# Two-layer transformer with dilated attention, gated convolution and Strassen-style feed-forward

A Trainium2 kernel in Tile, and a series of changes to it. Each change is traced through the code, then its result is given.

Each of two layers normalises its input, runs gated convolution units and three dilated attention groups, projects the result back onto `x`, and ends in a squared-Relu feed-forward whose products follow a Strassen-like list, `PRODUCTS` or `LAST`. TensorE multiplies operands that are split into a high and a low float32r part, with three matmuls per product accumulating in PSUM. ScalarE and VectorE drain the PSUM pairs, form the splits and update `x` in place, while DMAs stream weights and caches. Working tiles rotate through tagged slots, such as `act` (6), `big` (3), `out` (2), `xh` and `xl` (8 each), and the PSUM tags `pa` and `pb` (2 each). Tracked reads and writes, the first-write order of each tag and `tc.issue_after` edges order the work.

## The inputs

The reference program's inputs, by name, type and shape:

~~~text
x_prompt: float32 [1, 1024, 1024]
x_sample: float32 [8, 1, 1024]
cache_kv_w128: float32 [2, 8, 2, 128, 4, 64]
cache_kv_w512: float32 [2, 8, 2, 512, 4, 64]
cache_kv_w2048: float32 [2, 8, 2, 2048, 4, 64]
state_conv: float32 [2, 8, 30, 768]
w_in: float32 [2, 1024, 3840]
w_o: float32 [2, 1024, 1024]
conv_w: float32 [2, 31, 768]
conv_b: float32 [2, 768]
conv_ln_g: float32 [2, 768]
conv_ln_b: float32 [2, 768]
norm_mix: float32 [2, 1024]
norm_ffn: float32 [2, 1024]
w_up: float32 [2, 1024, 4096]
w_down: float32 [2, 4096, 1024]
norm_final: float32 [1024]
~~~

## The kernel

This version passes the check below. Parts that the changes do not touch are left out, as marked.

~~~python
from contextlib import ExitStack, contextmanager, nullcontext
import concourse.bass as bass
import concourse.tile as tile
from concourse import mybir
from concourse._compat import with_exitstack
F32 = mybir.dt.float32
F32R = mybir.dt.float32r
AF = mybir.ActivationFunctionType
ALU = mybir.AluOpType
AX = mybir.AxisListType
PSUM = bass.MemoryType.PSUM
DRAM = bass.MemoryType.DRAM
P = 128
D = 1024
KD = D // P
SEQ = 1024
NB = 8
TOK = SEQ + NB
DEPTH = 2
HD = 64
GROUPS = ((128, 1), (512, 4), (2048, 16))
CD = 768
NCT = CD // P
CW = 31
DFF = 4096
FCH = 512
ASCALE = HD ** -0.5
BANKS = {'mm': 2, 'sc': 2, 'tr': 2, 'pv': 1, 'ln': 1}
CONV_LATER = 1300
RAW = 3
VB = 9
QB = 3
PIECE_SOON = 2000
NORM_LATER = 0
QCHUNKS = ((0, 512), (512, 256), (768, 264))
CHUNKS = ((0, 384), (384, 384), (768, 264))
NORM_ROUNDS = tuple((c,) for c in CHUNKS)
LN_ROUNDS = (CHUNKS,)
TH = TOK // 2
TQ = TH // 2
HALVES = ((0, TH), (TH, TH))
QUARTERS = tuple((TQ * i, TQ) for i in range(4))
PRODUCTS = (("a12", "b21"), ("a11", "b11"), ("s2", "t2"), ("s1", "t1"), ("s3", "t3"), ("s4", "b22"), ("a22", "t4"))
LAST = (("a11", "b11"), ("s2", "t2"), ("s1", "t1"), ("s3", "t3"), ("s4", "b22"), ("a22", "t4"), ("a12", "b21"))
GROUP_SOON = 420
SUMS_SOON = 200
LAST_SOON = 900
GATE_SOON = 300
SCORES_LATER = 600
STEPS = (('g', 0), ('v', 2), ('g', 1), ('g', 2), ('qk', 2, 0), ('at', 2, 0), ('qk', 2, 1), ('at', 2, 1), ('g', 3), ('v', 1), ('g', 4), ('qk', 1, 0), ('at', 1, 0), ('g', 5), ('qk', 0, 0), ('qk', 1, 1), ('ln',), ('at', 1, 1), ('v', 0), ('at', 0, 0), ('qk', 0, 1), ('mg', 0), ('sv',), ('at', 0, 1), ('mg', 1))
UNITS = tuple(s for s in STEPS if s[0] in ("g", "v", "qk"))
# ... lines 52 to 57 left out
NPIECE = len(UNITS) * 4 + 16 + (DFF // FCH) * 16
# ... lines 59 to 79 left out
):
    nc = tc.nc
    const = ctx.enter_context(tc.tile_pool(name="const", bufs=1))
    wp = ctx.enter_context(tc.tile_pool(name="wp", bufs=1))
    xs = ctx.enter_context(tc.tile_pool(name="xs", bufs=1))
    tp = ctx.enter_context(tc.tile_pool(name="tp", bufs=1))
    dp = ctx.enter_context(tc.tile_pool(name="dp", bufs=1, space=DRAM))
    state = {"piece": 0, "next": 0, "bank": 0, "norm": 1, "lent": []}
    def open_banks(name):
        state["scope"] = ExitStack()
        state["ps"] = state["scope"].enter_context(tc.tile_pool(name=name, bufs=1, space=PSUM, reuse_waits="tile"))
        for tag in ("sc", "mm", "tr", "pv", "ln"):
            bank(tag, f"first_{tag}{name}")
    def ps_mm(name):
        if state["lent"]:
            return bank(state["lent"].pop(0), name)
        return bank("mm", name)
    def bank(tag, name):
        return state["ps"].tile([P, 512], F32, tag=tag, name=name, bufs=BANKS[tag])
    open_banks("ps0")
    banks = ("mm", "sc", "tr", "mm", "sc", "tr", "pv")
    def ps_any(name):
        state["bank"] += 1
        return bank(banks[state["bank"] % 7], name)
    def ps_x(name):
        return bank("ln", name)
    def ps_n(name):
        state["norm"] += 1
        return bank(("ln", "tr")[state["norm"] % 2], name)
    def ps_s(name):
        return state["ps"].tile([P, 2, 256], F32, tag="sc", name=name, bufs=2)
    def ps_t(name):
        return state["ps"].tile([P, 4, P], F32, tag="tr", name=name, bufs=2)
    def ps_o(name):
        return state["ps"].tile([P, 4, P], F32, tag="pv", name=name, bufs=1)
    NC_L = 34
    prm = const.tile([P, DEPTH * NC_L + 8], F32, name="prm")
    nc.scalar.dma_start(prm, cols)
    ones = const.tile([P, P], F32, name="ones")
    nc.vector.memset(ones, 1.0)
    eps_of = {}
    for eps in (1e-6, 1e-5):
        e = eps_of[eps] = const.tile([P, 1], F32, name=f"eps{len(eps_of)}")
        nc.vector.memset(e, eps)
    half_eps = const.tile([P, 1], F32, name="half_eps")
    nc.vector.memset(half_eps, -0.5e-6)
    first_table = const.tile([P, 1], F32, name="first_table")
    nc.scalar.activation(first_table, ones[:, 0:1], AF.Abs_reciprocal_sqrt)
    spread = const.tile([P, 4, P], F32, name="spread")
# ... lines 129 to 132 left out
    @contextmanager
    def later(off):
        tc.cur_priority += off
        yield
        tc.cur_priority -= off
    def next_piece():
        with later(-min(PIECE_SOON, tc.cur_priority)):
            return piece()
    def load_piece(i, pool, tag, bufs):
        n = state["piece"]
        state["piece"] = n + 1
        raw = pool.tile([P, 2, 256], F32, tag=tag, name=f"raw{i}", bufs=bufs)
# ... lines 145 to 150 left out
    def split_piece(raw, name):
        hi = wp.tile([P, 2, 256], F32R, tag="whi", name=f"whi{name}", bufs=5)
        lo = wp.tile([P, 2, 256], F32R, tag="wlo", name=f"wlo{name}", bufs=5)
# ... lines 154 to 156 left out
    def piece():
        i = state["next"]
        state["next"] = i + 1
        return piece_at(i)
    def piece_at(i):
        return split_piece(load_piece(i, wp, "raw", RAW), i)
# ... lines 163 to 187 left out
        def __init__(self):
            self.last = None
        def __call__(self, emit):
            with tc.issue_after(self.last.ins) if self.last else nullcontext():
                self.last = emit()
    def prow(l, what, j):
        base = {"mix": 0, "ffn": 8, "cb": 16, "lg": 22, "lb": 28}[what]
        return prm[:, NC_L * l + base + j:NC_L * l + base + j + 1]
    def big(name, dt=F32):
        return tp.tile([P, TOK], dt, tag="big", name=name, bufs=3)
    def act(k, name):
        return tp.tile([P, TOK], F32, tag="act", name=name, bufs=NCT) if k < NCT else big(name)
    def spare(name):
        return tp.tile([P, TOK], F32, tag="out", name=name, bufs=2)
    def norm_split(xk, gcol, nm, by_chunks=False):
        xh, xl, acc = [], [], None
        for k in range(KD):
            x = xk(k)
            h = xs.tile([P, TOK], F32R, tag="xh", name=f"xh{nm}_{k}", bufs=8)
            lo = xs.tile([P, TOK], F32R, tag="xl", name=f"xl{nm}_{k}", bufs=8)
# ... lines 208 to 212 left out
            if acc is None:
                acc = tp.tile([P, TOK], F32, tag="acc", name=f"acc{nm}", bufs=1)
# ... lines 215 to 223 left out
    def newton(y, v, t):
        nc.vector.scalar_tensor_tensor(t, y, -0.5, y, op0=ALU.mult, op1=ALU.mult)
        nc.vector.tensor_tensor(t, t, v, op=ALU.mult)
        nc.vector.scalar_tensor_tensor(y, t, 1.5, y, op0=ALU.add, op1=ALU.mult)
    def rstd_from(acc, n, eps, nm, tmp, rounds, bank_of=ps_x, more=()):
# ... lines 229 to 231 left out
        for chunks in rounds:
# ... lines 233 to 247 left out
            for (lo, w), a in zip(chunks, at):
# ... lines 249 to 252 left out
                nc.scalar.activation(acc[:, lo:lo + w], b[:, :w], AF.Copy)
    def quarter_sums(p, sq, first=True, last=True):
        m = TH // 4
        for q in range(4):
            state["sum"] = nc.tensor.matmul(p[32 * q:32 * q + 32, 0:m], ones[:, 0:32], sq[:, m * q:m * q + m], start=first, stop=last,
                                            tile_position=(0, 32 * q), skip_group_check=True)
    def rstd_sums(acc, a, nm, p, more=()):
        parts = (acc[:, a:a + TH], *more)
        for i, sq in enumerate(parts):
            quarter_sums(p, sq, i == 0, i == len(parts) - 1)
        return power(p, f"{nm}{a}")
# ... lines 264 to 284 left out
    def layer(l, x_dram, xin, last):
        nm = f"L{l}"
        xh, xl, rstd, norm_rest = xin
        with ExitStack() as pa:
            ap_ = pa.enter_context(tc.tile_pool(name=f"A{l}", bufs=1, reuse_waits="tile"))
            rc = ap_.tile([P, 3, 8], F32, tag="rc", name=f"rc{nm}")
            rcs = ap_.tile([NB, 1], F32, tag="rcs", name=f"rcs{nm}")
            def columns():
                rd = dp.tile([TOK], F32, tag="rd", name=f"rd{nm}", bufs=1)
# ... lines 294 to 303 left out
            mask = ap_.tile([P, 256], F32, tag="mask", name=f"mask{nm}")
            mask2 = ap_.tile([P, P], F32, tag="mask2", name=f"mask2{nm}")
            trig = ap_.tile([P, 3, 8, 2, 16], F32, tag="trig", name=f"trig{nm}")
# ... lines 307 to 316 left out
            srow = ap_.tile([P, 3, 32], F32, tag="srow", name=f"srow{nm}")
            snew = ap_.tile([NB, 4, 3], F32, tag="snew", name=f"snew{nm}")
            def utmp(name):
                return ap_.tile([P, CW - 1 + SEQ], F32, tag="u", name=name, bufs=2)[:, 0:TOK]
            def fir(l, j, u, c):
                hw = SEQ // 2
                bx = ap_.tile([P, 2, hw + 16], F32, tag="bx", name=f"bx{nm}_{j}", bufs=1)
# ... lines 324 to 329 left out
                for (dst, taps, src, tap), bs in zip(runs, (prow(l, "cb", j), None, cb2[:, l, j:j + 1])):
                    if bs is None:
                        nc.scalar.activation(dst, src(0), AF.Copy, scale=tap(0))
                    else:
                        nc.scalar.activation(dst, src(0), AF.Identity, scale=tap(0), bias=bs)
                    for m in range(1, taps):
                        nc.vector.scalar_tensor_tensor(dst, src(m), tap(m), dst, op0=ALU.mult, op1=ALU.add)
                nc.vector.tensor_tensor(c[:, hw:SEQ], c[:, hw:SEQ], c[:, 0:hw], op=ALU.subtract)
                nc.vector.tensor_tensor(c[:, hw:SEQ], c[:, hw:SEQ], b[:, 1:hw + 1], op=ALU.subtract)
                nc.vector.tensor_tensor(c[:, 0:hw], c[:, 0:hw], b[:, 0:hw], op=ALU.add)
                return bx
            def glu(j, pieces):
                gt = big(f"gt{nm}_{j}")
                u = ap_.tile([P, CW - 1 + SEQ], F32, tag="u", name=f"u{nm}_{j}", bufs=2)
                us = ap_.tile([P, NB, CW], F32, tag="us", name=f"us{nm}_{j}", bufs=1)
                nc.sync.dma_start(us[:, :, 0:CW - 1], stateT[l, j])
                nc.gpsimd.memset(u[:, 0:CW - 1], 0.0)
                for f, chunks in ((1, QUARTERS[2:]), (0, QUARTERS[2:]), (1, QUARTERS[:2]), (0, QUARTERS[:2])) if norm_rest and j == 0 \
                        else ((1, CHUNKS), (0, CHUNKS)):
                    ps = []
                    if chunks[0] == QUARTERS[0] and f == 1:
                        norm_rest[0]()
                    for lo, w in chunks:
# ... lines 353 to 399 left out
            def sample_rows(zz, g, o):
# ... lines 401 to 403 left out
                z = ap_.tile([NB, 256], F32, tag="zs", name=f"zs{nm}_{g}{o}", bufs=1)
                nc.scalar.activation(z, t[:NB, 0:2, :].rearrange("p a b -> p (a b)"), AF.Copy, scale=rcs)
                return z
            def kv_out(g, n, kv, h0, nh, src):
                o = kvp[g][l, kv, :, h0:h0 + nh, :].rearrange("t h d -> t (h d)")
                if g == 0:
# ... lines 410 to 416 left out
            def v_unit(g, pieces):
                zz = [proj(pieces, g, f, f"zv{nm}_{g}{f}") for f in range(2)]
                vt[g] = []
                for n0 in range(0, 8, 2):
# ... lines 421 to 424 left out
                    for i in range(2):
                        n = n0 + i
                        v = ap_.tile([P, 256], F32, tag="v", name=f"v{nm}_{g}{n}", bufs=VB)
# ... lines 428 to 432 left out
                vdram[g] = dp.tile([NB, 256], F32, tag=f"vd{g}", name=f"vd{nm}_{g}", bufs=1)
# ... lines 434 to 439 left out
            def spread_q(p, zq):
                for b0 in range(0, NB, 4):
                    kc = ap_.tile([P, 4, P], F32, tag="kvc", name=f"kq{nm}_{p}{b0}", bufs=2)
                    nc.sync.dma_start(kc, caches[0][l, b0:b0 + 4, 0, :, 2 * p:2 * p + 2, :].rearrange("b i h d -> i b (h d)"))
                    dq = ap_.tile([P, 4, P], F32, tag="pT", name=f"dq{nm}_{p}{b0}", bufs=2)[:NB]
# ... lines 445 to 452 left out
            def qk_unit(g, p, pieces):
                zz = [proj(pieces, g, f, f"zk{nm}_{g}{p}{f}") for f in range(2)]
                z = sample_rows(zz, g, 256 * p)
                tmp = ap_.tile([NB, 1, 4, 16], F32, tag="rts", name=f"rts{nm}_{g}{p}")
# ... lines 457 to 463 left out
                else:
                    if p == 0:
                        qdram[g] = dp.tile([NB, 256], F32, tag=f"qd{g}", name=f"qd{nm}_{g}", bufs=1)
                    nc.gpsimd.dma_start(qdram[g][:, P * p:P * p + P], z[:, 0:P])
                prod = ap_.tile([NB, P], F32, tag="rtmp", name=f"prod{nm}_{g}{p}", bufs=2)
# ... lines 469 to 471 left out
                kT = ap_.tile([P, 8, P], F32, tag="kT", name=f"kT{nm}_{g}{p}", bufs=2)
                qT = []
                for half in range(2):
                    tq, tk = ps_t(f"tq{nm}_{g}{p}{half}"), ps_t(f"tk{nm}_{g}{p}{half}")
                    for two in range(2):
                        n0 = 4 * half + 2 * two
                        st = ap_.tile([P, 2, 256], F32, tag="st", name=f"st{nm}_{g}{p}{n0}", bufs=2)
# ... lines 479 to 485 left out
                        tmp = ap_.tile([P, 2, 4, 16], F32, tag="rtmp", name=f"rt{nm}_{g}{p}{n0}", bufs=2)
# ... lines 487 to 493 left out
                    q = ap_.tile([P, 4, P], F32, tag="qT", name=f"qT{nm}_{g}{p}{half}", bufs=QB)
# ... lines 495 to 498 left out
            def attend(g, p, qT, kT):
                if g not in stat:
                    stat[g] = ap_.tile([P, 8, 8], F32, tag="stat", name=f"stat{nm}_{g}", bufs=2)
                o_t = spare(f"O{nm}_{g}{p}")
                O = o_t[:, 0:SEQ]
                for half in range(2):
                    po = ps_o(f"po{nm}_{g}{p}{half}")
                    for n0 in range(4 * half, 4 * half + 4, 2):
# ... lines 507 to 517 left out
                        for i, (n, blocks, w) in enumerate(tiles):
                            sm = ap_.tile([P, 2, 256], F32, tag="sm", name=f"sm{nm}_{g}{p}{n}", bufs=2)
# ... lines 520 to 528 left out
                        for sm, (n, blocks, w) in zip(sms, tiles):
# ... lines 530 to 534 left out
                            pT = ap_.tile([P, 4, P], F32, tag="pT", name=f"pT{nm}_{g}{p}{n}", bufs=2)
# ... lines 536 to 550 left out
                if g > 0:
                    od = dp.tile([P, SEQ], F32, tag=f"od{g}{p}", name=f"od{nm}_{g}{p}", bufs=1)
# ... lines 553 to 556 left out
            def group_end(g):
                if g > 0:
                    sd = dp.tile([SEQ, 8], F32, tag=f"sd{g}", name=f"sd{nm}_{g}", bufs=1)
# ... lines 560 to 566 left out
            def sample_scores(g):
                dil = GROUPS[g][1]
                for b in range(0, NB, 2):
                    kc = ap_.tile([P, 2, 256], F32, tag="kvc", name=f"kc{nm}_{g}{b}", bufs=2)
                    qb = ap_.tile([P, 2, 256], F32, tag="kvc", name=f"qb{nm}_{g}{b}", bufs=2)
                    nc.sync.dma_start(kc, caches[g][l, b:b + 2, 0].rearrange("b (i s) h d -> i s b (h d)", s=dil)[:, 0])
                    nc.gpsimd.dma_start(qb.rearrange("p b d -> p (b d)"),
                                        qdram[g][b:b + 2, :].rearrange("b d -> (b d)").unsqueeze(0).to_broadcast([P, 512]))
                    with later(SCORES_LATER):
                        nc.vector.tensor_tensor(kc, kc, qb, op=ALU.mult)
                        nc.vector.tensor_reduce(srow[:, g, 4 * b:4 * b + 8], kc.rearrange("p b (h d) -> p (b h) d", d=HD),
                                                axis=AX.X, op=ALU.add)
            mst = ap_.tile([P, 2, 8, 8], F32, tag="mst", name=f"mst{nm}")
            def sample_softmax():
                pt = ps_t(f"sT{nm}")
                for g in range(3):
                    nc.tensor.transpose(pt[:32, g, :], srow[:, g, :], ident)
                sT = ap_.tile([32, 3, P], F32, tag="sm", name=f"sTs{nm}", bufs=2)
                nc.vector.tensor_copy(sT, pt[:32, 0:3, :])
                pn = ps_t(f"pm{nm}")
                nc.tensor.matmul(pn[:32, 0, 0:12], sel_t, snew.rearrange("p h g -> p (h g)"), start=True, stop=True)
                dg = ap_.tile([32, 3, 4], F32, tag="dg", name=f"dm{nm}")
                nc.vector.tensor_tensor(dg, pn[:32, 0, 0:12].rearrange("p (h g) -> p g h", g=3),
                                        sel[:, NB:].unsqueeze(1).to_broadcast([32, 3, 4]), op=ALU.mult)
                sn = ap_.tile([32, 3], F32, tag="sn", name=f"sn{nm}")
                nc.vector.tensor_reduce(sn, dg, axis=AX.X, op=ALU.add)
                sm = ap_.tile([32, 8], F32, tag="ssm", name=f"ssm{nm}")
                nc.vector.tensor_reduce(sm[:, 0:1], sT.rearrange("p g k -> p (g k)"), axis=AX.X, op=ALU.max)
                nc.vector.tensor_reduce(sm[:, 1:2], sn, axis=AX.X, op=ALU.max)
                nc.vector.tensor_scalar(sm[:, 2:3], sm[:, 0:1], sm[:, 1:2], -ASCALE, op0=ALU.max, op1=ALU.mult)
                nc.scalar.activation(sT, sT, AF.Exp, bias=sm[:, 2:3], scale=ASCALE, accum_out=sm[:, 3:4])
                nc.scalar.activation(sn, sn, AF.Exp, bias=sm[:, 2:3], scale=ASCALE, accum_out=sm[:, 4:5])
                nc.vector.tensor_tensor(sm[:, 5:6], sm[:, 3:4], sm[:, 4:5], op=ALU.add)
                nc.vector.reciprocal(sm[:, 6:7], sm[:, 5:6])
                nc.vector.tensor_scalar(sT, sT, sm[:, 6:7], None, op0=ALU.mult)
                nc.vector.tensor_scalar(sn, sn, sm[:, 6:7], None, op0=ALU.mult)
                pk = ps_t(f"pk{nm}")
                for g in range(3):
                    nc.tensor.transpose(pk[:, g, 0:32], sT[:, g, :], ident[:32, :32])
                pk_s = ap_.tile([P, 3, 32], F32, tag="pks", name=f"pks{nm}")
                nc.vector.tensor_copy(pk_s, pk[:, 0:3, 0:32])
                dg = ap_.tile([32, 4, 3], F32, tag="dg", name=f"dg{nm}")
                nc.vector.tensor_tensor(dg, sn.unsqueeze(1).to_broadcast([32, 4, 3]),
                                        sel[:, NB:].unsqueeze(2).to_broadcast([32, 4, 3]), op=ALU.mult)
                pn = ps_t(f"pn{nm}")
                nc.tensor.matmul(pn[:NB, 0, 0:12], sel[:, 0:NB], dg.rearrange("p h g -> p (h g)"), start=True, stop=True)
                pn_s = ap_.tile([NB, 4, 3], F32, tag="pns", name=f"pns{nm}")
                nc.vector.tensor_copy(pn_s, pn[:NB, 0, 0:12].rearrange("p (h g) -> p h g", g=3))
                return pk_s, pn_s
            def sample_values(pk_s, pn_s):
                vacc = []
                for g in range(3):
                    for i in range(2):
                        if g:
                            vc = ap_.tile([P, 2, SEQ // 2 + 16], F32, tag="bx", name=f"vc{nm}_{g}{i}", bufs=1)
# ... lines 622 to 633 left out
                for g in range(3):
                    vn = ap_.tile([NB, 4, HD], F32, tag="kvc", name=f"vnew{nm}_{g}", bufs=2)
# ... lines 636 to 650 left out
            def merge(p):
                mx = ap_.tile([P, 8, 2], F32, tag="mx", name=f"mx{nm}_{p}")
                ww = ap_.tile([P, 3, 8, 2], F32, tag="ww", name=f"ww{nm}_{p}")
                dn = ap_.tile([P, 8, 2], F32, tag="dn", name=f"dn{nm}_{p}")
                t = ap_.tile([P, 8, 2], F32, tag="mt", name=f"mt{nm}_{p}")
# ... lines 656 to 669 left out
                for g in (0, 2, 1):
                    if g > 0:
                        O = ap_.tile([P, SEQ], F32, tag="kT", name=f"Ol{nm}_{g}{p}", bufs=2)
                        nc.gpsimd.dma_start(O, odram[g, p])
                    else:
                        O = att[p]
                    for half in range(2):
                        pw = ps_t(f"pw{nm}_{g}{p}{half}") if p else ps_x(f"pw{nm}_{g}{p}{half}").rearrange("p (a b) -> p a b", a=4)
                        cs = slice(512 * half, 512 * half + 512)
                        wb = ap_.tile([P, 4, 2, HD], F32, tag="kvc", name=f"wb{nm}_{g}{p}{half}", bufs=2)
# ... lines 680 to 686 left out
            def conv_norm():
                acc = tp.tile([P, TOK], F32, tag="acc", name=f"lnacc{nm}", bufs=1)
# ... lines 689 to 737 left out
            def cat_split(k, src, halves):
                h = xs.tile([P, TOK], F32R, tag="xh", name=f"ch{nm}_{k}", bufs=8)
                lo = xs.tile([P, TOK], F32R, tag="xl", name=f"cl{nm}_{k}", bufs=8)
# ... lines 741 to 752 left out
            def x_again():
                t = act(len(x), f"x{nm}_{len(x)}")
                nc.scalar.dma_start(t, x_dram(len(x)))
                x.append(t)
# ... lines 757 to 762 left out
            for p in range(2):
                nc.vector.tensor_copy(att[p][:, SEQ:], so[:, p, :])
                cat_split(p, att[p], False)
            def w_job(part, un, f, pieces, k0, nk, lo, w, bank_of):
                p = bank_of(f"wo{nm}_{part}{un}{f}{lo}")
                ws_job(p, pieces, P * f, ch[k0:k0 + nk], cl[k0:k0 + nk], lo, w)
                xo = x[2 * un + f][:, lo:lo + w]
                nc.vector.tensor_tensor(xo, xo, p[:, :w], op=ALU.add)
        def w_job(un, f, pieces, lo, w):
            p = ps_mm(f"wo{nm}_{un}{f}{lo}")
            ws_job(p, pieces, P * f, ch[2:], cl[2:], lo, w)
# ... lines 774 to 781 left out
        with ExitStack() as pb:
            bp = pb.enter_context(tc.tile_pool(name=f"B{l}", bufs=1, reuse_waits="tile"))
            pf = pb.enter_context(tc.tile_pool(name=f"pf{l}", bufs=1, space=PSUM, reuse_waits="tile"))
            base = l * NPIECE + len(UNITS) * 4 + 16
            def pair(tag, name):
                return pf.tile([P, 2, 512], F32, tag=tag, name=name, bufs=2)
            def parts_of(op, name):
                out = []
                for i in range(2):
                    if op in ("t3", "b11", "t2", "t1", "b12"):
                        hl = [xs.tile([P, TOK], F32R, tag=t, name=f"{op}{t}{name}{i}", bufs=8) for t in ("xh", "xl")]
                    else:
                        hl = [bp.tile([P, TOK], F32R, tag=t, name=f"{op}{t}{name}{i}", bufs=6) for t in ("oh", "ol")]
                    out.append(tuple(t.rearrange("p (k t) -> p k t", k=2) for t in hl))
                return out
            def held(ids):
                h, lo = (bp.tile([P, TOK], F32R, tag=t, name=f"{t}w{ids[0]}", bufs=6) for t in ("oh", "ol"))
# ... lines 799 to 806 left out
            def block(out, f, pieces, parts, first, last):
                for q in range(2):
                    for k, (h, lo_t) in enumerate(parts):
                        wh, wl = (t[:, k % 2, P * f:P * f + P] for t in pieces[k // 2])
                        h, lo_t = (t[:, TQ * q:TQ * q + TQ] for t in (h, lo_t))
                        o = out[:, q, 0:TQ]
                        nc.tensor.matmul(o, wh, h, start=first and k == 0, stop=False, skip_group_check=True)
                        nc.tensor.matmul(o, wh, lo_t, start=False, stop=False, skip_group_check=True)
                        state["mm"] = nc.tensor.matmul(o, wl, h, start=False, stop=last and k == len(parts) - 1, skip_group_check=True)
# ... lines 816 to 822 left out
            acc = tp.tile([P, TOK], F32, tag="acc", name=f"accf{nm}", bufs=1)
            class Norm:
                def __init__(self, a):
                    self.a, self.sq, self.n = a, [], 0
                def take(self, k):
                    xk = x[k][:, self.a:self.a + TH]
                    nc.gpsimd.dma_start(x_scr[:, k, self.a:self.a + TH], xk)
                    self.n += 1
                    cs = slice(self.a, self.a + TH)
                    if self.n == 1:
                        nc.scalar.activation(acc[:, cs], xk, AF.Square)
                        return
                    sq = spare(f"sqf{nm}{k}{self.a}")[:, 0:TH]
                    nc.scalar.activation(sq, xk, AF.Square)
                    if self.n > KD - 2 and not self.a:
                        self.sq.append(sq)
                    else:
                        nc.vector.tensor_tensor(acc[:, cs], acc[:, cs], sq, op=ALU.add)
                def sums(self):
                    p = pair("pb", f"rsf{nm}{self.a}")[:, 0, :]
                    self.y = rstd_sums(acc, self.a, f"f{nm}", p, self.sq)
                def spread(self):
                    b, m = pair("pa" if self.a else "pb", f"rbf{nm}{self.a}"), TH // 4
                    for q in range(4):
                        state["sum"] = nc.tensor.matmul(b[:, q // 2, m * (q % 2):m * (q % 2) + m], spread[:, q, :], self.y, start=True,
                                                        stop=True, skip_group_check=True)
                    nc.scalar.activation(acc[:, self.a:self.a + TH].rearrange("p (q n) -> p q n", q=2), b[:, :, 0:TQ], AF.Copy)
                def scale(self, ks):
                    for k in ks:
                        xk = x[k][:, self.a:self.a + TH]
                        mm = nc.vector.scalar_tensor_tensor(xk, xk, prow(l, "ffn", k), acc[:, self.a:self.a + TH], op0=ALU.mult, op1=ALU.mult)
                    return mm
            norms = [Norm(a) for a, _ in HALVES]
            def cat(ks, a):
                return [(ch[k][:, a:a + TH], cl[k][:, a:a + TH]) for k in ks]
            def add_to(k, a, p):
                xo = x[k][:, a:a + TH].rearrange("p (q n) -> p q n", q=2)
                with later(-min(LAST_SOON, tc.cur_priority)):
                    return nc.vector.tensor_tensor(xo, xo, p[:, :, 0:TQ], op=ALU.add)
            def projection(t, beside=(), scaling=()):
                a, norm = HALVES[t][0], norms[t]
                order, scaling = InOrder(), list(scaling)
                def take(k, p):
                    if scaling:
                        order(lambda: add_to(k, a, p))
                        for emit in (scaling.pop(0), scaling.pop(0)):
                            order(emit)
                    else:
                        add_to(k, a, p)
                    norm.take(k)
                out = [pair("pa", f"wl{nm}{t}{f}") for f in range(2)]
                for f in range(2):
                    block(out[f], f, last_un, cat(range(2, KD), a), True, False)
                    if beside:
                        beside[f]()
                for f in range(2):
                    block(out[f], f, w_att[3:], cat(range(2), a), False, True)
                    take(6 + f, out[f])
                for un in range(3):
                    for f in range(2):
                        p = pair(("pb", "pa", "pb")[un], f"wa{nm}{t}{un}{f}")
                        block(p, f, w_att[un:un + 1], cat(range(2), a), True, True)
                        take(2 * un + f, p)
            ops = {}
            def splits(op, src):
                o = ops[op] = parts_of(op, f"U{nm}")
                def split(i):
                    h, lo_t = (t[:, i % 2, :] for t in o[i // 2])
                    nc.scalar.activation(h, src(i), AF.Copy)
                    return nc.vector.tensor_tensor(lo_t, src(i), h.bitcast(F32), op=ALU.subtract)
                return [lambda i=i: split(i) for i in range(4)]
            def split_tokens(op, src):
                for split in splits(op, src):
                    split()
            b11, b12 = (lambda i: x[i][:, 0:TH]), (lambda i: x[i][:, TH:])
            b21, b22 = (lambda i: x[4 + i][:, 0:TH]), (lambda i: x[4 + i][:, TH:])
            projection(0)
            nc.scalar.activation(first_table, x[0][:, 0:1], AF.Abs_reciprocal_sqrt)
            scales = [lambda k=k: norms[0].scale((k,)) for k in range(KD)]
            projection(1, (norms[0].sums, norms[0].spread),
                       (*scales[4:], *splits("b21", b21), *scales[:4], *splits("b11", b11)))
            with later(-min(GROUP_SOON, tc.cur_priority)):
                w0 |= {"a12": [piece_at(base + 2), piece_at(base + 3)], "a22": [piece_at(base + 6), piece_at(base + 7)]}
            c0 = {}
            def first_chunk(t, beside={}):
                names = ("f11", "f21") if t == 0 else ("f12", "f22")
                out = {}
                o = ("b21", "b11") if t == 0 else ("b22", "b12")
                steps = [(names[i % 2], blk, o[i // 2], f) for i, blk in enumerate(("a12", "a22", "a11", "a21")) for f in range(2)]
                if t == 0:
                    steps = [steps[i] for i in (0, 1, 2, 4, 5, 3, 6, 7)]
                for n, blk, op, f in steps:
                    first = (n, f) not in out
                    if first:
                        out[n, f] = pair("pa" if n[1:2] == "1" else "pb", f"{n}u{nm}{f}")
                    parts = [(h[:, k, :], lo_t[:, k, :]) for h, lo_t in ops[op] for k in range(2)]
                    with tc.issue_after(state["mm"].ins) if t == 0 else nullcontext():
                        block(out[n, f], f, w0[blk], parts, first, not first)
                    if (n, blk, f) in beside:
                        beside[n, blk, f]()
                    if not first:
                        if f == 0:
                            c0[n] = (tp.tile([P, TOK], F32, tag="acc", name=f"f21{nm}_0", bufs=1) if n == "f21" else
                                     spare(f"f11{nm}_0") if n == "f11" else
                                     tp.tile([P, TOK], F32, tag="act", name=f"{n}{nm}_0", bufs=NCT))
                        o = c0[n].rearrange("p (f q n) -> p f q n", f=2, q=2)[:, f]
                        nc.scalar.activation(o, out[n, f][:, :, 0:TQ], AF.Relu)
                        if f:
                            nc.scalar.activation(c0[n], c0[n], AF.Square)
            def tied(emit):
                with tc.issue_after(state["mm"].ins):
                    emit()
                state["mm"] = state["sum"]
            first_chunk(0, {("f11", "a11", 0): lambda: tied(norms[1].sums), ("f11", "a11", 1): lambda: tied(norms[1].spread)})
            order = InOrder()
            scales = [lambda k=k: norms[1].scale((k,)) for k in range(KD)]
            for emit in (*scales[4:], *splits("b22", b22), *scales[:4], *splits("b12", b12)):
                order(emit)
            first_chunk(1)
            o = ops["t2"] = parts_of("t2", f"U{nm}")
            ops["t1"] = None
            for i in range(4):
                nc.vector.tensor_tensor(b11(i), b12(i), b11(i), op=ALU.subtract)
            for i in range(2):
                t2 = big(f"t2{nm}_{i}").rearrange("p (k t) -> p k t", k=2)
                for j in range(2):
                    nc.vector.tensor_tensor(t2[:, j, :], b22(2 * i + j), b11(2 * i + j), op=ALU.subtract)
                nc.scalar.activation(o[i][0], t2, AF.Copy)
                nc.vector.tensor_tensor(o[i][1], t2, o[i][0].bitcast(F32), op=ALU.subtract)
                for j in range(2):
                    nc.vector.tensor_tensor(b21(2 * i + j), b21(2 * i + j), t2[:, j, :], op=ALU.subtract)
            split_tokens("t1", b11)
            for i in range(4):
                nc.vector.tensor_tensor(b12(i), b22(i), b12(i), op=ALU.subtract)
            split_tokens("t3", b12)
            split_tokens("t4", b21)
            def group(name, idx, drain, order=PRODUCTS, beside={}, early=False):
                raw, w = {}, {}
                def load(blk):
                    raw[blk] = [load_piece(idx(blk, i), *((wp, "raw", RAW) if blk == "a12" else (bp, "rawb", 7))) for i in range(2)]
                def sums(step):
                    if step == "s2":
                        for n in ("s1", "s2"):
                            t = tp.tile([P, TOK], F32, tag="act", name=f"{n}{name}", bufs=NCT) if early else spare(f"{n}{name}")
                            raw[n] = [t[:, 512 * i:512 * i + 512].rearrange("p (a b) -> p a b", a=2) for i in range(2)]
                        todo = [("s1", "a21", "a22", ALU.add), ("s2", "s1", "a11", ALU.subtract), ("s3", "a11", "a21", ALU.subtract)]
                        raw["s3"], raw["s4"] = raw["a21"], raw["s2" if order is LAST else "a12"]
                    elif step == "s4" and order is LAST:
                        todo = []
                    else:
                        return
                    if (step == "s4") == (order is LAST):
                        todo.append(("s4", "a12", "s2", ALU.subtract))
                    for o, a, b, op in todo:
                        for i in range(2):
                            nc.vector.tensor_tensor(raw[o][i], raw[a][i], raw[b][i], op=op)
                banks = {}
                with later(-min(GROUP_SOON, tc.cur_priority)):
                    for blk in ("a12", "a11", "a21", "a22"):
                        load(blk)
                for blk, op in order:
                    with later(-min(SUMS_SOON if early and blk == "s2" else GROUP_SOON, tc.cur_priority)):
                        sums(blk)
                    with later(-min(GROUP_SOON, tc.cur_priority)):
                        w = [split_piece(raw[blk][i], f"{blk}{name}{i}") for i in range(2)]
                        if (blk,) in beside:
                            beside[blk,]()
                    tag, first, last = {"a12": ("d", True, True), "a11": ("a", True, False), "s2": ("a", False, False),
                                        "s1": ("b", True, False), "s3": ("a", False, False), "s4": ("b", False, True),
                                        "a22": ("a", False, True)}[blk]
                    by_quarters = order is LAST and blk == LAST[-1][0]
                    for q, f in ((0, 0), (0, 1), (1, 0), (1, 1)) if by_quarters else ((0, 0), (1, 0), (0, 1), (1, 1)):
                        if first and q == 0:
                            banks[tag, f] = pair("pa" if tag == "a" else "pb", f"p{tag}{name}{f}")
                        elif by_quarters and q == 1:
                            banks[tag, f] = pair(("pa", "pb")[f], f"p{tag}{name}{f}b")
                        out = banks[tag, f]
                        with tc.issue_after(beside["last"][-1].ins) if beside.get("last") else nullcontext():
                            for k in range(4):
                                wh, wl = (t[:, k % 2, P * f:P * f + P] for t in w[k // 2])
                                h, lo_t = (t[:, k % 2, TQ * q:TQ * q + TQ] for t in ops[op][k // 2])
                                o = out[:, q, 0:TQ]
                                nc.tensor.matmul(o, wh, h, start=first and k == 0, stop=False, skip_group_check=True)
                                nc.tensor.matmul(o, wh, lo_t, start=False, stop=False, skip_group_check=True)
                                mm = nc.tensor.matmul(o, wl, h, start=False, stop=last and k == 3, skip_group_check=True)
                        if "last" in beside:
                            beside["mm"] = mm
                        if by_quarters:
                            with later(-LAST_SOON):
                                beside["ending"](lambda: drain(blk, f, q, out[:, q, 0:TQ]))
                            if (blk, q, f) in beside:
                                beside[blk, q, f]()
# ... lines 1015 to 1019 left out
            NG = DFF // FCH
            fd = [dp.tile([7, P, TOK], F32, tag=f"fd{g}", name=f"fd{nm}_{g}", bufs=1) for g in range(NG)]
# ... lines 1022 to 1031 left out
            for g in range(1, NG):
                c = {}
                def drain(step, f, _, p, g=g, c=c):
                    def room(n):
                        if f == 0:
                            c[n] = tp.tile([P, TOK], F32, tag="act", name=f"{n}{nm}_{g}", bufs=NCT)
                        return two(c[n])[:, f]
                    def square(n):
                        if f == 1:
                            nc.vector.scalar_tensor_tensor(c[n], c[n], 0.0, c[n], op0=ALU.max, op1=ALU.mult)
                    def add(n):
                        t = two(c[n])[:, f]
                        nc.vector.tensor_tensor(t, t, p, op=ALU.add)
                        square(n)
# ... lines 1046 to 1114 left out
    class Last:
        def __init__(self, l):
            self.l = l
        def steps(self, y, pair):
            self.y, self.pair = y, pair
            self.ordered = InOrder()
            self.acc = tp.tile([P, TOK], F32, tag="acc", name=f"accl{self.l}", bufs=1)
# ... lines 1122 to 1135 left out
        def take(self, k, a, n):
            x, cs = self.y[k][:, a:a + n], slice(a, a + n)
            if self.l < DEPTH - 1:
                g = prow(self.l + 1, "mix", k)
                if k not in self.xh:
                    for t, to in (("xh", self.xh), ("xl", self.xl)):
                        to[k] = xs.tile([P, TOK], F32R, tag=t, name=f"{t}m{self.l + 1}_{k}", bufs=8)
                nc.scalar.activation(self.xh[k][:, cs], x, AF.Copy, scale=g)
                nc.vector.scalar_tensor_tensor(self.xl[k][:, cs], x, g, self.xh[k][:, cs].bitcast(F32), op0=ALU.mult, op1=ALU.subtract)
                nc.sync.dma_start(x_scr[:, k, cs], x)
            if a // TQ in self.begun:
                name = f"sql{self.l}{k}{a}"
                sq = (spare(name) if self.l < DEPTH - 1 else xs.tile([P, TOK], F32, tag="xl", name=name, bufs=8))[:, 0:n]
                nc.scalar.activation(sq, x, AF.Square)
                if a == TH and (self.l == DEPTH - 1 or k < 6) or a == 0 and n == TH and k == 7 and self.l == DEPTH - 1:
                    self.more[a].append(sq)
                elif self.l == DEPTH - 1 and n == TQ:
                    self.more[a].append(sq)
                else:
                    nc.vector.tensor_tensor(self.acc[:, cs], self.acc[:, cs], sq, op=ALU.add)
            else:
                nc.scalar.activation(self.acc[:, cs], x, AF.Square)
                self.begun |= set(range(a // TQ, (a + n) // TQ))
# ... lines 1159 to 1169 left out
        def first(self):
            for k in range(4):
                self.take(k, 0, TOK)
        def second(self, k):
            with later(-LAST_SOON):
                self.take(k, TH, TH)
                self.take(k + 1, TH, TH)
        def third(self):
            with later(-LAST_SOON), tc.issue_after(self.beside["mm"].ins):
                self.power = rstd_sums(self.acc, TH, f"l{self.l}", self.pair("pb", f"rsl{self.l}")[:, 0, :], self.more[TH])
            self.beside["last"].append(state["sum"])
# ... lines 1181 to 1192 left out
        def quarter(self, q):
            for k in (4, 5):
                self.take(k, TQ * q, TQ)
        def sums(self, q):
            if self.l < DEPTH - 1:
                if q == 0:
                    self.spread_second()
                return
            cs = slice(TQ * q, TQ * q + TQ)
            p = self.pair("pb", f"rsq{q}")[:, 0, 0:TQ]
            parts = [self.acc[:, cs], *(sq[:, cs] for sq in self.more[0] if sq.shape[-1] == TH), *(sq for sq in self.more[TQ * q] if sq.shape[-1] == TQ)]
            with tc.issue_after(self.beside["mm"].ins):
                for i, sq in enumerate(parts):
                    mm = nc.tensor.matmul(p, ones, sq, start=i == 0, stop=i == len(parts) - 1)
            self.beside["last"].append(mm)
            vt = spare(f"rqy{q}")
            self.v, self.t = vt[:, 0:TQ], vt[:, TQ:2 * TQ]
            y = self.acc[:, cs]
            nc.scalar.activation(y, p, AF.Abs_reciprocal_sqrt, scale=1.0 / D, bias=eps_of[1e-6])
            nc.scalar.activation(self.v, p, AF.Identity, scale=-0.5 / D, bias=half_eps)
            nc.scalar.activation(self.t, y, AF.Square)
# ... lines 1214 to 1221 left out
        def rest(self):
            def sums():
                self.power = rstd_sums(self.acc, 0, f"l{self.l}", ps_x(f"rsl{self.l}"))
            return sums, lambda: rstd_spread(self.power, self.acc, 0, ps_n)
    x_scr = dp.tile([P, KD, TOK], F32, tag="xscr", name="x_scr", bufs=1)
    h, lo, acc, sq = norm_split(first, lambda k: prow(0, "mix", k), "m0", True)
    ident = const.tile([P, P], F32, name="ident")
    trig_s = const.tile([NB, 2, 16], F32, name="trig_s")
    sel = const.tile([32, NB + 4], F32, name="sel")
    sel_t = const.tile([NB, 32], F32, name="sel_t")
    cwt = const.tile([P, DEPTH, NCT, CW], F32, name="cwt")
# ... lines 1233 to 1238 left out
    hsum = const.tile([P, DEPTH, NCT, 16], F32, name="hsum")
    nc.vector.tensor_copy(hsum[:, :, :, 15], cwt[:, :, :, 0])
    nc.vector.tensor_tensor(hsum[:, :, :, 0:15], cwt[:, :, :, 30:0:-2], cwt[:, :, :, 29::-2], op=ALU.add)
    cb2 = const.tile([P, DEPTH, NCT], F32, name="cb2")
# ... lines 1243 to 1252 left out
_KV = ("cache_kv_w128", "cache_kv_w512", "cache_kv_w2048")
# ... lines 1254 to 1265 left out
    def trig(t):
        ang = t.astype(np.float32)[..., None] * inv
        cos, sin = np.cos(ang.astype(np.float64)), np.sin(ang.astype(np.float64))
        return np.stack([np.concatenate([cos, cos], axis=-1), np.concatenate([-sin, sin], axis=-1)], axis=-2).astype(np.float32)
# ... lines 1270 to 1278 left out
    def unit(w):
        st.extend(w.reshape(w.shape[0] // 256, 2, P, 256).transpose(0, 2, 1, 3))
# ... lines 1281 to 1303 left out
_OUTS = ([("yT", (P, KD, TOK))]
# ... lines 1305 to 1308 left out
def _build(arrays):
# ... lines 1310 to 1312 left out
    ins = [nc.dram_tensor(f"in_{i}_dram", a.shape, mybir.dt.from_np(a.dtype), kind="ExternalInput").ap()
           for i, a in enumerate(arrays)]
    outs = [nc.dram_tensor(f"out_{n}_dram", s, F32, kind="ExternalOutput").ap() for n, s in _OUTS]
# ... lines 1316 to 1336 left out
~~~

## The check

Each version is built for the chip and then run in the instruction-level simulator with its race detector on. The run must end, and the outputs must be finite and agree with the reference within bounds. A version can fail by a data race (a PSUM bank conflict among them), a semaphore race, a deadlock, NaN or inf, wrong values, a read of memory that it has not written, or a refusal by the build. The simulator fills memory that was never written with NaN and refuses most reads of bytes that still belong to an earlier tile. Tile gives a tile its slot at its first write; tiles of one tag take their slots in the order in which the code first writes them, while other ready work may be reordered; a deadlock over slots is found when the kernel is built.

## Change 1, to the kernel above

~~~diff
--- before.py
+++ after.py
@@ -327,13 +327,14 @@
                 runs = ((c[:, 0:hw], 16, lambda m: u[:, 30 - 2 * m:30 - 2 * m + SEQ:2], lambda m: cwt[:, l, j, 30 - 2 * m:31 - 2 * m]),
                         (b[:, 1:hw + 1], 15, lambda m: u[:, 31 - 2 * m:30 - 2 * m + SEQ:2], lambda m: cwt[:, l, j, 29 - 2 * m:30 - 2 * m]),
                         (c[:, hw:SEQ], 16, lambda m: xs_[:, 15 - m:15 - m + hw], lambda m: hsum[:, l, j, m:m + 1]))
+                steps = state["steps"] = []
                 for (dst, taps, src, tap), bs in zip(runs, (prow(l, "cb", j), None, cb2[:, l, j:j + 1])):
                     if bs is None:
                         nc.scalar.activation(dst, src(0), AF.Copy, scale=tap(0))
                     else:
                         nc.scalar.activation(dst, src(0), AF.Identity, scale=tap(0), bias=bs)
                     for m in range(1, taps):
-                        nc.vector.scalar_tensor_tensor(dst, src(m), tap(m), dst, op0=ALU.mult, op1=ALU.add)
+                        steps.append(nc.vector.scalar_tensor_tensor(dst, src(m), tap(m), dst, op0=ALU.mult, op1=ALU.add))
                 nc.vector.tensor_tensor(c[:, hw:SEQ], c[:, hw:SEQ], c[:, 0:hw], op=ALU.subtract)
                 nc.vector.tensor_tensor(c[:, hw:SEQ], c[:, hw:SEQ], b[:, 1:hw + 1], op=ALU.subtract)
                 nc.vector.tensor_tensor(c[:, 0:hw], c[:, 0:hw], b[:, 0:hw], op=ALU.add)
@@ -572,7 +573,7 @@
                     nc.sync.dma_start(kc, caches[g][l, b:b + 2, 0].rearrange("b (i s) h d -> i s b (h d)", s=dil)[:, 0])
                     nc.gpsimd.dma_start(qb.rearrange("p b d -> p (b d)"),
                                         qdram[g][b:b + 2, :].rearrange("b d -> (b d)").unsqueeze(0).to_broadcast([P, 512]))
-                    with later(SCORES_LATER):
+                    with later(SCORES_LATER), tc.issue_after(state["steps"][5 + 6 * b].ins):
                         nc.vector.tensor_tensor(kc, kc, qb, op=ALU.mult)
                         nc.vector.tensor_reduce(srow[:, g, 4 * b:4 * b + 8], kc.rearrange("p b (h d) -> p (b h) d", d=HD),
                                                 axis=AX.X, op=ALU.add)
@@ -923,10 +924,11 @@
                     if not first:
                         if f == 0:
                             c0[n] = (tp.tile([P, TOK], F32, tag="acc", name=f"f21{nm}_0", bufs=1) if n == "f21" else
-                                     spare(f"f11{nm}_0") if n == "f11" else
+                                     spare(f"f11{nm}_0") if n == "f11" else big(f"f12{nm}_0") if n == "f12" else
                                      tp.tile([P, TOK], F32, tag="act", name=f"{n}{nm}_0", bufs=NCT))
                         o = c0[n].rearrange("p (f q n) -> p f q n", f=2, q=2)[:, f]
-                        nc.scalar.activation(o, out[n, f][:, :, 0:TQ], AF.Relu)
+                        with tc.issue_after(t2_read.ins) if n == "f12" else nullcontext():
+                            nc.scalar.activation(o, out[n, f][:, :, 0:TQ], AF.Relu)
                         if f:
                             nc.scalar.activation(c0[n], c0[n], AF.Square)
             def tied(emit):
@@ -938,7 +940,6 @@
             scales = [lambda k=k: norms[1].scale((k,)) for k in range(KD)]
             for emit in (*scales[4:], *splits("b22", b22), *scales[:4], *splits("b12", b12)):
                 order(emit)
-            first_chunk(1)
             o = ops["t2"] = parts_of("t2", f"U{nm}")
             ops["t1"] = None
             for i in range(4):
@@ -950,8 +951,9 @@
                 nc.scalar.activation(o[i][0], t2, AF.Copy)
                 nc.vector.tensor_tensor(o[i][1], t2, o[i][0].bitcast(F32), op=ALU.subtract)
                 for j in range(2):
-                    nc.vector.tensor_tensor(b21(2 * i + j), b21(2 * i + j), t2[:, j, :], op=ALU.subtract)
+                    t2_read = nc.vector.tensor_tensor(b21(2 * i + j), b21(2 * i + j), t2[:, j, :], op=ALU.subtract)
             split_tokens("t1", b11)
+            first_chunk(1)
             for i in range(4):
                 nc.vector.tensor_tensor(b12(i), b22(i), b12(i), op=ALU.subtract)
             split_tokens("t3", b12)
@@ -963,7 +965,7 @@
                 def sums(step):
                     if step == "s2":
                         for n in ("s1", "s2"):
-                            t = tp.tile([P, TOK], F32, tag="act", name=f"{n}{name}", bufs=NCT) if early else spare(f"{n}{name}")
+                            t = big(f"{n}{name}") if early and n == "s2" else spare(f"{n}{name}")
                             raw[n] = [t[:, 512 * i:512 * i + 512].rearrange("p (a b) -> p a b", a=2) for i in range(2)]
                         todo = [("s1", "a21", "a22", ALU.add), ("s2", "s1", "a11", ALU.subtract), ("s3", "a11", "a21", ALU.subtract)]
                         raw["s3"], raw["s4"] = raw["a21"], raw["s2" if order is LAST else "a12"]
~~~

The change orders the `sample_scores` Vector work behind steps of `fir`, moves `first_chunk(1)` after the `t1` split, puts `f12` and the early `s2` in `big` slots, and the early `s1` in `out`. Two things are to be checked: whether `t2`, `f12` and the early `s2` can take `big` slots in first-write order without a cycle, and whether `state["steps"][5 + 6 * b]` always names an already emitted instruction.

`big` has three slots, and `act` sends `x[6]` and `x[7]` there. The third is first written by the two `t2` tiles, then by `f12`; the three `big` tiles of `fold(0, c0)` come next, and `s2` follows them. Each `t2` is read by its Copy, a low-part subtraction and two `b21` updates, none of which needs `f12`, so the slot passes on. `t2_read` is on VectorE and the Relu on ScalarE, so that edge adds nothing; first-write order suffices.

While `f12` holds the third slot, the `big` tiles of `fold(0, c0)`, which come ahead of `s2`, need those of `x[6]` and `x[7]`, last read by the `t4` split. `b21` and `b22` hold four of six `oh` slots; the rest come free with the `first_chunk(1)` matmuls, which need only their four PSUM pairs. These matmuls also free `b12` for `t3`, which releases `x[0]` to `x[3]` for `f22`. `s1` sits beside `f11` in `out`.

`fir` appends 15 + 14 + 15 = 44 instructions, and `5 + 6 * b` is 5, 17, 29 or 41. An entry exists only once its instruction was emitted, so each edge points backwards; `STEPS` runs `('g', 0)` before the `qk` units that fill `qdram`, and the `fir` steps use no `kvc` tile.

Verdict: it passes the check.

Result: the version passed the check.

## Change 2, to the kernel above

~~~diff
--- before.py
+++ after.py
@@ -842,10 +842,10 @@
                     p = pair("pb", f"rsf{nm}{self.a}")[:, 0, :]
                     self.y = rstd_sums(acc, self.a, f"f{nm}", p, self.sq)
                 def spread(self):
-                    b, m = pair("pa" if self.a else "pb", f"rbf{nm}{self.a}"), TH // 4
+                    b, m = pair("pb", f"rbf{nm}{self.a}"), TH // 4
                     for q in range(4):
-                        state["sum"] = nc.tensor.matmul(b[:, q // 2, m * (q % 2):m * (q % 2) + m], spread[:, q, :], self.y, start=True,
-                                                        stop=True, skip_group_check=True)
+                        nc.tensor.matmul(b[:, q // 2, m * (q % 2):m * (q % 2) + m], spread[:, q, :], self.y, start=True, stop=True,
+                                         skip_group_check=True)
                     nc.scalar.activation(acc[:, self.a:self.a + TH].rearrange("p (q n) -> p q n", q=2), b[:, :, 0:TQ], AF.Copy)
                 def scale(self, ks):
                     for k in ks:
@@ -880,7 +880,7 @@
                     take(6 + f, out[f])
                 for un in range(3):
                     for f in range(2):
-                        p = pair(("pb", "pa", "pb")[un], f"wa{nm}{t}{un}{f}")
+                        p = pair(("pb", "pa", "pa")[(2 * un + f) % 3], f"wa{nm}{t}{un}{f}")
                         block(p, f, w_att[un:un + 1], cat(range(2), a), True, True)
                         take(2 * un + f, p)
             ops = {}
~~~

The change makes `Norm.spread` always take its pair from `pb` and no longer set `state["sum"]`, and alternates the pairs of the `w_att` blocks differently. Two things are to be checked: whether `rbf` can get a `pb` slot in `first_chunk(0)` beside `f21` and `rsf` without waiting on work behind it, and whether the instruction that `tied` leaves in `state["mm"]` yields an order that can be scheduled.

For `t == 0` the steps run 0, 1, 2, 4, 5, 3, 6, 7. So `pb` is first written by `f21` for `f` 0, then by `rsf`, `rbf` and `f21` for `f` 1. The first `f21` pair drains into tag `acc`, `bufs=1`, which frees only after `norms[1].scale`, and that needs `rbf`. `rbf` does not need that pair: its matmuls read `self.y`, which `power` makes from `rsf`, so the slot of `rsf` serves it. The Copy into `acc` then frees it for the second `f21`.

The `w_att` pairs come as `pb`, `pa`, `pa`, `pb`, `pa`, `pa`, and `add_to` reads each directly after its block.

`quarter_sums` sets `state["sum"]` in the `sums` call, so after the spread `tied` leaves the last `rsf` matmul in `state["mm"]`. The next block, `f21` with `a22` for `f` 1, is issued behind that older matmul, a backward edge. Its place after `rbf` comes from the `pb` slot, and `block` then renews `state["mm"]`.

Verdict: it passes the check.

Result: the version passed the check.

## Change 3, on top of change 1

~~~diff
--- before.py
+++ after.py
@@ -885,15 +885,16 @@
                         block(p, f, w_att[un:un + 1], cat(range(2), a), True, True)
                         take(2 * un + f, p)
             ops = {}
-            def splits(op, src):
+            def splits(op, src, behind=None):
                 o = ops[op] = parts_of(op, f"U{nm}")
                 def split(i):
                     h, lo_t = (t[:, i % 2, :] for t in o[i // 2])
-                    nc.scalar.activation(h, src(i), AF.Copy)
+                    with tc.issue_after(behind.ins) if behind else nullcontext():
+                        nc.scalar.activation(h, src(i), AF.Copy)
                     return nc.vector.tensor_tensor(lo_t, src(i), h.bitcast(F32), op=ALU.subtract)
                 return [lambda i=i: split(i) for i in range(4)]
-            def split_tokens(op, src):
-                for split in splits(op, src):
+            def split_tokens(op, src, behind=None):
+                for split in splits(op, src, behind):
                     split()
             b11, b12 = (lambda i: x[i][:, 0:TH]), (lambda i: x[i][:, TH:])
             b21, b22 = (lambda i: x[4 + i][:, 0:TH]), (lambda i: x[4 + i][:, TH:])
@@ -924,11 +925,10 @@
                     if not first:
                         if f == 0:
                             c0[n] = (tp.tile([P, TOK], F32, tag="acc", name=f"f21{nm}_0", bufs=1) if n == "f21" else
-                                     spare(f"f11{nm}_0") if n == "f11" else big(f"f12{nm}_0") if n == "f12" else
+                                     spare(f"f11{nm}_0") if n == "f11" else
                                      tp.tile([P, TOK], F32, tag="act", name=f"{n}{nm}_0", bufs=NCT))
                         o = c0[n].rearrange("p (f q n) -> p f q n", f=2, q=2)[:, f]
-                        with tc.issue_after(t2_read.ins) if n == "f12" else nullcontext():
-                            nc.scalar.activation(o, out[n, f][:, :, 0:TQ], AF.Relu)
+                        state["read"] = nc.scalar.activation(o, out[n, f][:, :, 0:TQ], AF.Relu)
                         if f:
                             nc.scalar.activation(c0[n], c0[n], AF.Square)
             def tied(emit):
@@ -940,6 +940,7 @@
             scales = [lambda k=k: norms[1].scale((k,)) for k in range(KD)]
             for emit in (*scales[4:], *splits("b22", b22), *scales[:4], *splits("b12", b12)):
                 order(emit)
+            first_chunk(1)
             o = ops["t2"] = parts_of("t2", f"U{nm}")
             ops["t1"] = None
             for i in range(4):
@@ -951,13 +952,12 @@
                 nc.scalar.activation(o[i][0], t2, AF.Copy)
                 nc.vector.tensor_tensor(o[i][1], t2, o[i][0].bitcast(F32), op=ALU.subtract)
                 for j in range(2):
-                    t2_read = nc.vector.tensor_tensor(b21(2 * i + j), b21(2 * i + j), t2[:, j, :], op=ALU.subtract)
+                    nc.vector.tensor_tensor(b21(2 * i + j), b21(2 * i + j), t2[:, j, :], op=ALU.subtract)
             split_tokens("t1", b11)
-            first_chunk(1)
             for i in range(4):
                 nc.vector.tensor_tensor(b12(i), b22(i), b12(i), op=ALU.subtract)
-            split_tokens("t3", b12)
-            split_tokens("t4", b21)
+            split_tokens("t3", b12, state["read"])
+            split_tokens("t4", b21, state["read"])
             def group(name, idx, drain, order=PRODUCTS, beside={}, early=False):
                 raw, w = {}, {}
                 def load(blk):
~~~

The change puts `first_chunk(1)` back before the `t2` work, returns `f12` to an `act` slot, and issues the `t3` and `t4` copies behind the last Relu, kept in `state["read"]`. Two things are to be checked: whether `f12` and `f22` can get `act` slots without those copies having read `x`, and whether the early `s2` can still get its `big` slot after `t2`.

`act` has six slots, and `x[0]` to `x[5]` hold all of them. `first_chunk(1)` first writes `f12` and then `f22` there, through their Relus. `x[0]` to `x[3]` are still to be read as `b12` by the `t3` split, and `x[4]` and `x[5]` as `b21` by the `t4` split. The Copies of both splits now run under `tc.issue_after(behind.ins)`. `state["read"]` holds the last Relu traced, that of `f22` for `f` 1; it and the Copies are on ScalarE, so the edge applies.

The circle is closed. The `f12` Relu needs one of six `act` slots and none is free. A slot frees only after the `t3` or `t4` Copies. Those wait for the second `f22` Relu. `f22` needs an `act` slot too, after `f12` in first-write order.

In `big`, `x[6]` and `x[7]` hold two of three slots; the two `t2` tiles pass through the third and leave it for the tiles of `fold(0, c0)` and, after them, `s2`. That place holds, but the kernel deadlocks over `act`, and so `f12` and `f22` keep both `pa` and both `pb` pairs.

Verdict: it deadlocks.

Result: the version deadlocked.

~~~text
DeadlockException: Deadlock detected!
Tile raw109_7492 (needed by I-7493, InstDMACopy from kernel.py::145) is waiting for a slot of tag 'rawb' of pool 'B0' (bufs=7); all of that tag's slots are held by raw108_7490, raw92_7026, raw93_7028, raw96_7031, raw97_7033, raw98_7036, raw99_7038.
Tile raw111_7487 (needed by I-7488, InstDMACopy from kernel.py::145) is waiting for a slot of tag 'raw' of pool 'wp' (bufs=3); all of that tag's slots are held by raw110_7485, raw94_7021, raw95_7024.
Tile f12L0_0_6857 (needed by I-6858, InstActivation from kernel.py::931) is waiting for a slot of tag 'act' of pool 'tp' (bufs=6); all of that tag's slots are held by xL0_0_5403, xL0_1_5411, xL0_2_5419, xL0_3_5427, xL0_4_5435, xL0_5_5443.
[cut]
~~~

## Change 4, on top of change 1

~~~diff
--- before.py
+++ after.py
@@ -924,11 +924,10 @@
                     if not first:
                         if f == 0:
                             c0[n] = (tp.tile([P, TOK], F32, tag="acc", name=f"f21{nm}_0", bufs=1) if n == "f21" else
-                                     spare(f"f11{nm}_0") if n == "f11" else big(f"f12{nm}_0") if n == "f12" else
+                                     spare(f"f11{nm}_0") if n == "f11" else
                                      tp.tile([P, TOK], F32, tag="act", name=f"{n}{nm}_0", bufs=NCT))
                         o = c0[n].rearrange("p (f q n) -> p f q n", f=2, q=2)[:, f]
-                        with tc.issue_after(t2_read.ins) if n == "f12" else nullcontext():
-                            nc.scalar.activation(o, out[n, f][:, :, 0:TQ], AF.Relu)
+                        state["read"] = nc.scalar.activation(o, out[n, f][:, :, 0:TQ], AF.Relu)
                         if f:
                             nc.scalar.activation(c0[n], c0[n], AF.Square)
             def tied(emit):
@@ -965,7 +964,7 @@
                 def sums(step):
                     if step == "s2":
                         for n in ("s1", "s2"):
-                            t = big(f"{n}{name}") if early and n == "s2" else spare(f"{n}{name}")
+                            t = tp.tile([P, TOK], F32, tag="act", name=f"{n}{name}", bufs=NCT) if early and n == "s2" else spare(f"{n}{name}")
                             raw[n] = [t[:, 512 * i:512 * i + 512].rearrange("p (a b) -> p a b", a=2) for i in range(2)]
                         todo = [("s1", "a21", "a22", ALU.add), ("s2", "s1", "a11", ALU.subtract), ("s3", "a11", "a21", ALU.subtract)]
                         raw["s3"], raw["s4"] = raw["a21"], raw["s2" if order is LAST else "a12"]
~~~

The change returns `f12` and the early `s2` to `act` slots, drops the `t2_read` edge, and stores the Relu in `state["read"]`. Two things are to be checked: whether `f12`, `f22` and the early `s2` get `act` slots in first-write order as `x` is released, and whether `t3` can take the `xh` and `xl` slots of `b12` while the Relus of `first_chunk(1)` wait.

`x[0]` to `x[5]` fill the six `act` slots, and `f12`, `f22` and the early `s2` are first written there in that order; `s1` is in `out`. `x[0]` to `x[3]` are last read by the `t1` split, as `b11`, and by the `t3` split, as `b12`. The Copy in `splits` stands under no `issue_after`, so a waiting Relu does not hold it back on ScalarE. Once `t3` is split, four slots are free for these three tiles and the `f11` of `g == 1`, which is first written ahead of `s2`.

`xh` and `xl` have eight slots each, and `b11`, `b12`, `t2` and `t1` take two apiece, so `t3` needs those of `b12`. Their readers are the `a11` and `a21` blocks of `first_chunk(1)`. These accumulate into the two `pa` and two `pb` pairs that the `a12` and `a22` blocks opened, so they need no new PSUM slot and no Relu. The matmuls finish while the Relus wait, `b12` is freed, `t3` reads `x`, and the Relus receive their slots. Every wait points at work that can run without the waiter.

Verdict: it passes the check.

Result: the version passed the check.

## Change 5, on top of change 4

~~~diff
--- before.py
+++ after.py
@@ -939,6 +939,7 @@
             scales = [lambda k=k: norms[1].scale((k,)) for k in range(KD)]
             for emit in (*scales[4:], *splits("b22", b22), *scales[:4], *splits("b12", b12)):
                 order(emit)
+            first_chunk(1)
             o = ops["t2"] = parts_of("t2", f"U{nm}")
             ops["t1"] = None
             for i in range(4):
~~~

The change adds a call of `first_chunk(1)` before the `t2` work and leaves the later call in place. Two things are to be checked: whether both calls can get their `pa` and `pb` pairs and their `act` slots without waiting on `t3` or `t4` in a cycle, and whether the second call finds `w0` and the `b22` and `b12` splits intact and leaves the right tiles in `c0`.

One call takes two `pa` pairs for `f12` and two `pb` pairs for `f22`, which is every slot of both tags. The Relus of the first call free them, and `f12` needs an `act` slot for that. `x[0]` to `x[5]` hold all six. `x[0]` to `x[3]` wait for the `t3` split, which needs `xh` slots. `b11`, `b12`, `t2` and `t1` hold all eight. The later call still has to read `b12`, and the products that read the other six tiles take their PSUM pairs after that call. That call needs the first `f12` pairs back, so the circle is closed.

`x[4]` and `x[5]` give no way out: the `t4` split needs `oh` slots, where `b21` and `b22` have four of six and weight tiles from `held` the other two, not yet read by the later call.

The later call would find `w0` and both splits intact, since tiles stay until their last reader, and would leave its own equal tiles in `c0`. It never starts: the build deadlocks over `pa`, `act` and `xh`.

Verdict: it deadlocks.

Result: the version deadlocked.

~~~text
DeadlockException: Deadlock detected!
Tile raw109_7696 (needed by I-7697, InstDMACopy from kernel.py::145) is waiting for a slot of tag 'rawb' of pool 'B0' (bufs=7); all of that tag's slots are held by raw108_7694, raw92_7230, raw93_7232, raw96_7235, raw97_7237, raw98_7240, raw99_7242.
Tile raw111_7691 (needed by I-7692, InstDMACopy from kernel.py::145) is waiting for a slot of tag 'raw' of pool 'wp' (bufs=3); all of that tag's slots are held by raw110_7689, raw94_7225, raw95_7228.
Tile whia12UL0_11_7249 (needed by I-7251, InstActivation from kernel.py::154) is waiting for a slot of tag 'whi' of pool 'wp' (bufs=5); all of that tag's slots are held by whi78_6457, whi79_6463, whi82_6470, whi83_6476, whia12UL0_10_7245.
[cut]
~~~
